# A change to a kernel

A Trainium2 kernel in Tile. Each change is traced through the code before it is run; then its result is given, and at the end why.

## The inputs

From the reference program:

~~~python
D_MODEL = 1024
BATCH = 1
SEQ = 256
DEPTH = 1
N_MEM = 256
EPS = 1e-6
GLA_HEADS = 4
GLA_DK = D_MODEL // 16
GLA_DV = D_MODEL // 8
GLA_RANK = 16
GLA_GATE_NORMALIZER = 16.0
GLA_CHUNK = 64
MOBA_HEADS = 4
MOBA_DH = D_MODEL // 16
MOBA_BLOCK = 256
MOBA_TOPK = 3
MOBA_QBLOCK = 128
MEM_HEADS = 4
MEM_DH = D_MODEL // 16
GLA_QK_W = GLA_HEADS * GLA_DK
GLA_V_W = GLA_HEADS * GLA_DV
MOBA_W = MOBA_HEADS * MOBA_DH
MEM_W = MEM_HEADS * MEM_DH
D_MIX = GLA_V_W + MOBA_W + MEM_W
IN_SPLITS = (GLA_QK_W, GLA_QK_W, GLA_V_W, GLA_V_W, GLA_RANK, MOBA_W, MOBA_W, MOBA_W, MEM_W)
D_IN = sum(IN_SPLITS)
N_GROUPS = 4
EXPERTS_PER_GROUP = 8
N_EXPERTS = N_GROUPS * EXPERTS_PER_GROUP
MOE_TOPK = 2
MOE_FF = D_MODEL // 2
MOE_BLOCK = 128
DEPTH_2 = 2
N_MIXERS = 2
N_ATTN_LAYERS = (DEPTH_2 + 1) // 2
N_SSM_LAYERS = DEPTH_2 // 2
HEAD_DIM = 64
N_HEADS = D_MODEL // (2 * HEAD_DIM)
Q_BLOCK = 128
REL_BUCKETS = 32
REL_MAX_DIST = 128
GROUP_CH = 16
GROUPS = D_MODEL // GROUP_CH
SSM_STATE = 64
def setup_inputs(seed=0):
    out = dict(first_inputs(seed))
    for name, value in second_inputs(seed + 1).items():
        if name != "x":
            out[name + "_2"] = value
    return out
def setup_inputs(seed=0):
    import zlib
    import numpy as np
    out = dict(_drawn_inputs(seed))
    spreads = {}
    factors = {'mem_norm_g': 8.0,
     'gla_out_norm_g': 22.44,
     'moba_q_norm_g': 31.181,
     'moba_k_norm_g': 27.407,
     'mem_q_norm_g': 8.0,
     'mem_k_norm_g': 8.0,
     'b_router_group': 51.615,
     'b_router_expert': 24.718,
     'ssm_lam_re_2': 200.0,
     'ssm_c_re_2': 123.528,
     'ssm_c_im_2': 124.536,
     'ssm_b_glu_2': 64.0,
     'b_gla_gk': 3.259,
     'ffn_norm_g': 7.601,
     'attn_subln_g_2': 43.768,
     'ssm_lam_im_2': 33.328,
     'ssm_log_dt_2': 37.248,
     'ssm_b_re_2': 45.736,
     'ssm_b_im_2': 45.584,
     'norm_g_2': 8.0,
     'attn_lam_2': 8.0,
     'rel_bias_2': 5.897,
     'ple_w_gate_2': 3.753}
    for name, (base, spread) in spreads.items():
        noise = np.random.default_rng([zlib.crc32(name.encode()), seed]).standard_normal(out[name].shape)
        drawn = base * np.exp(spread * noise) if base else spread * noise
        out[name] = jnp.asarray(drawn.astype(out[name].dtype))
    for name, factor in factors.items():
        out[name] = (out[name] * factor).astype(out[name].dtype)
    return out
~~~

## The kernel

This version passes the check below. Parts that the changes do not touch are left out, as marked.

~~~python
import math
from contextlib import nullcontext
import numpy as np
import concourse.bass as bass
from concourse import mybir
F32 = mybir.dt.float32
F32R = mybir.dt.float32r
BF = mybir.dt.bfloat16
I32 = mybir.dt.int32
AF = mybir.ActivationFunctionType
OP = mybir.AluOpType
AX = mybir.AxisListType
P = 128
# ... lines 14 to 16 left out
NE = 32
# ... lines 18 to 26 left out
def _units(w, nk, cols):
    k, c = w.shape
    assert c == cols
# ... lines 30 to 73 left out
def layout(i):
# ... lines 75 to 103 left out
    gu = np.empty((NE, 4, P, 2, 4, 2, P), np.float32)
    gu[..., 0, :] = g.reshape(NE, 4, 2, P, 4, P).transpose(0, 1, 3, 2, 4, 5)
    gu[..., 1, :] = u.reshape(NE, 4, 2, P, 4, P).transpose(0, 1, 3, 2, 4, 5)
    moe = np.empty((NE, 6, P, 2048), np.float32)
    moe[:, :4] = gu.reshape(NE, 4, P, 2048)
    moe[:, 4:] = d.reshape(NE, 4, P, 2, 512).transpose(0, 3, 2, 1, 4).reshape(NE, 2, P, 2048)
# ... lines 110 to 147 left out
    for l in range(2):
        ple.append(_units(i["ple_w_proj_2"][l], 2, 1024))
        wgt = i["ple_w_gate_2"][l]
        for hh in range(2):
            ple.append(_units(np.ascontiguousarray(wgt[:, 512 * hh:512 * hh + 512]), 4, 512))
# ... lines 153 to 175 left out
class Build:
# ... lines 177 to 181 left out
        V = self.nc.vector
# ... lines 183 to 199 left out
        V.scalar_tensor_tensor(t, t, RS_B, t, op0=OP.add, op1=OP.mult)
        V.scalar_tensor_tensor(w, t, RS_C, w, op0=OP.add, op1=OP.mult)
# ... lines 202 to 206 left out
        V.scalar_tensor_tensor(w, t, 1.5, w, op0=OP.add, op1=OP.mult)
        return w
    def squares(self, halves):
        ss = self.sm.tile([P, 2], F32, name="ss2", tag="ss2", bufs=4)
        for h in range(2):
            self.last = self.nc.scalar.activation(self.junk[:, 0:512], halves[h], AF.Square, accum_out=ss[:, h:h + 1])
# ... lines 213 to 234 left out
    def mm3(self, ps, act, ak, w, wk, c0, c1, first, last, pin=lambda i: i):
# ... lines 236 to 238 left out
        pin(nc.tensor.matmul(ps, hi[:, ak, :], whi[:, c0:c1], start=first, stop=False))
        pin(nc.tensor.matmul(ps, hi[:, ak, :], wlo[:, c0:c1], start=False, stop=False))
        pin(nc.tensor.matmul(ps, lo[:, ak, :], whi[:, c0:c1], start=False, stop=last))
# ... lines 242 to 281 left out
    def run(self):
        nc, tc, a = self.nc, self.tc, self.a
        from contextlib import ExitStack
        with ExitStack() as es:
# ... lines 286 to 288 left out
            self.dr = es.enter_context(tc.tile_pool(name="dr", bufs=1, space=bass.MemoryType.DRAM))
# ... lines 290 to 322 left out
    def acc(self, name="acc"):
        return self.ps.tile([P, 512], F32, name=name, tag="acc", bufs=4)
# ... lines 325 to 328 left out
    def block1(self):
# ... lines 330 to 412 left out
        def block(b):
            pss = [self.acc() if b == 1 else self.mmt() for _ in range(2)]
# ... lines 415 to 420 left out
        pss = [self.acc(), self.acc()]
# ... lines 422 to 478 left out
    def block1_out(self):
# ... lines 480 to 483 left out
        pss = [[self.acc(), self.acc()] for _ in range(2)]
        act = [[z[:, :, t * P:(t + 1) * P] for z in self.mix] for t in range(2)]
        def part(t, hh, w, k, first, last):
            self.mm3(pss[t][hh], act[t], k, w, k % 2, hh * 512, hh * 512 + 512, first, last)
        for i, k0 in ((0, 6), (1, 4)):
            w = self.split(ws[i], (2, 1024))
            for k in (k0, k0 + 1):
                for t in range(2):
                    for hh in range(2):
                        part(t, hh, w, k, k == 6, False)
# ... lines 494 to 496 left out
        for t in range(2):
# ... lines 498 to 500 left out
            for k in range(4):
                for hh in range(2):
                    part(t, hh, w[k // 2], k, False, k == 3)
            for hh in range(2):
                c = slice(hh * 512, (hh + 1) * 512)
                xs = self.x[t][:, c]
                nc.vector.tensor_tensor(xs, xs, pss[t][hh], OP.add)
                nc.scalar.activation(pss[t][hh], xs, AF.Square, accum_out=ss[:, hh:hh + 1])
                pt = self.tpt()
                for k in range(4):
                    nc.tensor.transpose(pt[:, k * P:(k + 1) * P], xs[:, k * P:(k + 1) * P], self.ident)
                nc.vector.tensor_copy(xT[:, 4 * hh:4 * hh + 4, :], pt.rearrange("p (a b) -> p a b", a=4))
                for k in range(4 * hh, 4 * hh + 4):
# ... lines 514 to 519 left out
    def prefetch(self, done, rings, eng=None, end=6 * NE):
        while len(self.units) < end:
            n = len(self.units)
            r = "a" if n >= 6 * (NE - 1) else CYCLE[n % len(CYCLE)]
# ... lines 524 to 526 left out
            if len(ring) >= size and ring[-size] >= done + (n == 6 * NE - 1):
# ... lines 528 to 562 left out
    def attn(self, kind, t, vs, dist):
        nc, b1, sm, V = self.nc, self.b1, self.sm, self.nc.vector
# ... lines 565 to 567 left out
        sp = [self.acc("s").rearrange("p (h k) -> p h k", h=2) for _ in range(2)]
# ... lines 569 to 599 left out
        po = self.acc("po")
# ... lines 601 to 612 left out
    def gla_prep(self, qk, lrT, wgk, rx):
# ... lines 614 to 629 left out
        for t in range(2):
            pc = self.acc("pc")
# ... lines 632 to 657 left out
    def gla_state(self, am, v):
        nc, b1, sm, V = self.nc, self.b1, self.sm, self.nc.vector
        mask = self.C("lt").bitcast(I32).unsqueeze(1).to_broadcast([P, 2, P])
        for t in range(2):
            ts_ = slice(t * P, (t + 1) * P)
            for m in range(2):
                r0 = 64 * m
                pa = self.acc("pa")
# ... lines 666 to 687 left out
        nc, b1, sm, V = self.nc, self.b1, self.sm, self.nc.vector
# ... lines 689 to 720 left out
    def moe(self):
        nc, mo = self.nc, self.mo
        tc, L, rs, V = self.tc, self.L, self.rs, self.nc.vector
# ... lines 724 to 773 left out
        V.memset(zero, 0.0)
        nc.tensor.matmul(pg1[:, 0:8 * CAP], zero[:, 0:P], zero, start=True, stop=False, skip_group_check=True)
        pin = tc.keep_in_program_order
        wz = mo.tile([P, 1024], BF, name="wz", tag="yhi", bufs=2)
        V.memset(wz[:, 0:512], 0.0)
        wps = self.acc("warm")
        for t in range(2):
            c = slice(32 * t, 32 * t + 32)
            pin(nc.tensor.matmul(pr[:, c], tri, ob[:, t, :], start=True, stop=t == 0))
            if t:
                pin(nc.tensor.matmul(pr[:, c], one, ob[:, 0, :], start=False, stop=True))
            self.warm(wz[:, 0:512], 2, wps, pin)
            V.scalar_tensor_tensor(pos[:, t, :], pr[:, c], 1.0, ob[:, t, :], op0=OP.add, op1=OP.mult)
            OH = one_hot(0, (t,), OH)
            for k in range(8):
                pin(nc.tensor.matmul(pg1[:, k * CAP:(k + 1) * CAP], self.x[t][:, k * P:(k + 1) * P], OH[:, t, 0, :],
                                     start=False, stop=t == 1, skip_group_check=True))
            if t == 0:
                self.warm(wz[:, 0:512], 7, wps, pin)
        nc.tensor.matmul(pr[:, 64:96], one, ob[:, 0, :], start=True, stop=False)
        nc.tensor.matmul(pr[:, 64:96], one, ob[:, 1, :], start=False, stop=True)
        def gained(dst, src, k0, n):
            V.tensor_tensor(dst, src.rearrange("p (a b) -> p a b", a=4),
                            self.p1("ffn_g")[:, k0:k0 + 4].unsqueeze(2).to_broadcast([P, 4, n]), OP.mult)
        slots, g = T("slots", [2, 32]), T("g", [2, 2])
        def slot_values():
            V.tensor_tensor(g[:, 1, :], mm[:, 1, :], mm[:, 0, :], OP.subtract)
            nc.scalar.activation(g[:, 1, :], g[:, 1, :], AF.Exp)
            V.tensor_scalar(g[:, 0, :], g[:, 1, :], 1.0, None, op0=OP.add)
            V.tensor_tensor(g[:, 0, :], g[:, 0, :], pg, OP.mult)
            V.reciprocal(g[:, 0, :], g[:, 0, :])
            V.tensor_tensor(g[:, 1, :], g[:, 1, :], g[:, 0, :], OP.mult)
            sl4 = self.C("slot4")
            psl = self.tpt("psl")
            ss = mo.tile([P, 4, P], F32, name="sl", tag="yhi", bufs=2)
            gs = mo.tile([P, 4, 2, 32], F32, name="gr", tag="yhi", bufs=2)
            for k in range(2):
                for t in range(2):
                    u, r_ = S("u", [32]), S("r_")
                    V.tensor_tensor(u, pr[:, 32 * t:32 * t + 32], oh[k][:, t, :], OP.mult)
                    V.tensor_reduce(r_, u, AX.X, OP.add)
                    s = ss[:, 2 * k + t]
                    V.tensor_scalar(s, sl4, r_, None, op0=OP.is_equal)
                    gr_ = gs[:, 2 * k + t]
                    V.tensor_scalar(gr_[:, 0, :], oh[k][:, t, :], g[:, k, t:t + 1], None, op0=OP.mult)
                    V.tensor_scalar(gr_[:, 1, :], oh[k][:, t, :], rs[t], None, op0=OP.mult)
                    nc.tensor.matmul(psl[:, 0:64], s, gr_.rearrange("p a e -> p (a e)"), start=k + t == 0, stop=k + t == 2)
            V.tensor_copy(slots, psl[:, 0:64].rearrange("p (a e) -> p a e", a=2))
        xg = mo.tile([P, 8, CAP], F32, name="xg1", tag="ylo", bufs=2)
        for h in range(2):
            gained(xg[:, 4 * h:4 * h + 4, :], pg1[:, 128 * h:128 * h + 128], 4 * h, CAP)
        def gather_steps(oh_of, n, x):
            xg = mo.tile([P, 8, n], F32, name="xg", tag="ylo" if n == CAP else "xg",
                         bufs=2 if n == CAP else 1)
            xt = []
            for half in range(2):
                c = slice(half * 512, half * 512 + 512)
                pt = self.tpt("pgx")
                for t in range(2):
                    nc.tensor.matmul(pt[:n, :], oh_of(t), x[t][:, c], start=t == 0, stop=t == 1)
                xt.append(mo.tile([P, 512], F32, name="xt", tag="yhi", bufs=2))
                if half == 0:
                    nc.scalar.activation(xt[half][:n, :], pt[:n, :], AF.Copy)
                else:
                    V.tensor_copy(xt[half][:n, :], pt[:n, :])
                yield
            for half in range(2):
                pt = self.tpt("pgx")
                for k in range(4):
                    nc.tensor.transpose(pt[:, k * n:(k + 1) * n], xt[half][:n, k * P:(k + 1) * P], self.ident[:n, :n])
                gained(xg[:, 4 * half:4 * half + 4, :], pt[:, 0:4 * n], 4 * half, n)
                yield xg
        def gather(oh_of, n, x):
            for xg in gather_steps(oh_of, n, x):
                pass
            return xg
        def expert(units, xg, s0, ohT, cols, acc, behind=None, mid=None):
            up = self.mmt("up")
            for k in range(8):
                u = units(k // 2).rearrange("p (k j c) -> p k j c", k=2, j=4)
# ... lines 854 to 859 stand in the diff
            hid = sg
            V.scalar_tensor_tensor(hid, up[:, P:256], rcol, sg, op0=OP.mult, op1=OP.mult)
            if behind:
                behind(hid)
            if mid:
                next(mid)
            pt = self.tpt("hidT")
            nc.tensor.transpose(pt[:, 0:P], hid, self.ident)
            hT = mo.tile([P, P], F32, name="hidT", tag="slk", bufs=2)
            V.tensor_copy(hT, pt[:, 0:P])
            if mid:
                next(mid)
            oT = ohT()
            ys = []
            for hh in range(2):
                pd = self.mmt("pd")
                if mid:
                    next(mid)
                u = units(4 + hh).rearrange("p (k c) -> p k c", k=4)
                for j in range(4):
                    nc.tensor.matmul(pd[32 * j:32 * j + 32, :], hT[:, 32 * j:32 * j + 32], u[:, j, :],
                                     start=True, stop=True, skip_group_check=True)
                yhi = mo.tile([P, 512], F32R, name="yhi", tag="yhi", bufs=2)
# ... lines 883 to 896 stand in the diff
                nc.tensor.matmul(po[:, t * P:(t + 1) * P], posb[:, t, e:e + 1].to_broadcast([P, P]), self.identb,
                                 start=True, stop=True)
            oT = mo.tile([P, 256], F32R, name="oT", tag="oT", bufs=1)
            V.tensor_scalar(oT, po[:, 0:256], self.C("slotp"), None, op0=OP.is_equal)
            return oT
        posb = T("posb", [2, 32], BF)
        V.tensor_copy(posb, pos)
        cmax = T("cmax", [1])
        V.tensor_reduce(cmax, pr[:, 64:96], AX.X, OP.max)
        cnt = T("cnt", [32])
        V.tensor_copy(cnt, pr[:, 64:96])
# ... lines 908 to 913 stand in the diff
                for p in self.rstack[::-1]:
                    p.__exit__(None, None, None)
                self.hlB = self.pool("hlB", HL, "right")
                self.hl = self.hlB.__enter__()
            s0 = CAP * (e % 4)
            if e not in (check, check + 1):
                self.prefetch(6 * e, RINGS, None, 6 * check + 13 if e < check else 6 * NE)
            def cols():
                if e == 0:
                    slot_values()
                return slots[:, 1, e:e + 1], slots[:, 0, e:e + 1]
            def behind(hid):
                mark = mo.tile([P, 1], F32, name="mark")
                with tc.issue_after(nc.gpsimd.tensor_copy(mark, hid[:, 0:1]).ins):
                    self.prefetch(6 * e, RINGS, nc.gpsimd)
            def mid():
                for xg_ in gather_steps(lambda t: OH[:, t].rearrange("p e s -> p (e s)"), P, self.x):
                    xgs.append(xg_)
# ... lines 932 to 938 stand in the diff
            elif e % 4 == 3 and e < NE - 1:
                OH = one_hot(e // 4 + 1)
                xg = gather(lambda t: OH[:, t].rearrange("p e s -> p (e s)"), P, self.x)
            if e == check:
                rv = nc.values_load(cnti[0:1, 0:1], min_val=0, max_val=256)
                with tc.If(rv > CAP):
                    self.overflow(cnt, cmax, pos, oh, g, gather, expert)
        for hh in range(2):
            for t in range(2):
                xs = self.x[t][:, hh * 512:(hh + 1) * 512]
                V.tensor_tensor(xs, xs, macc[t][hh], OP.add)
    def overflow(self, cnt, cmax, pos, oh, g, gather, expert):
        nc, tc, a, mo, V = self.nc, self.tc, self.a, self.mo, self.nc.vector
        nr = 256 // CAP
        flag = mo.tile([P, nr, NE], I32, name="flag", tag="OH", bufs=1)
        for r in range(nr):
            V.tensor_scalar(flag[:, r, :], cnt, float(CAP * r) + 0.5, None, op0=OP.is_gt)
        nrt = mo.tile([P, 1], F32, name="nrt")
        nri = mo.tile([P, 1], I32, name="nri")
        V.memset(nrt, 0.0)
        for r in range(nr):
            V.scalar_tensor_tensor(nrt, cmax, float(CAP * r) + 0.5, nrt, op0=OP.is_gt, op1=OP.add)
        V.tensor_copy(nri, nrt)
        Ga = mo.tile([P, 2, NE + 1], F32, name="Ga")
        for t in range(2):
            V.tensor_scalar(Ga[:, t, 0:NE], oh[0][:, t, :], g[:, 0, t:t + 1], None, op0=OP.mult)
            V.scalar_tensor_tensor(Ga[:, t, 0:NE], oh[1][:, t, :], g[:, 1, t:t + 1], Ga[:, t, 0:NE],
                                   op0=OP.mult, op1=OP.add)
            V.tensor_copy(Ga[:, t, NE:NE + 1], self.rs[t])
        xs = self.dr.tile([P, 2048], F32, name="xsave")
        for t in range(2):
            nc.sync.dma_start(xs[:, t * D:(t + 1) * D], self.x[t])
        ec = mo.tile([P, 1], F32, name="ec")
        rc = mo.tile([P, 1], F32, name="rc")
        V.memset(rc, 0.0)
        flat = flag.rearrange("p r e -> p (r e)")
        rounds = nc.values_load(nri[0:1, 0:1], min_val=0, max_val=nr)
        with tc.For_i(1, rounds, 1) as r:
            V.tensor_scalar(rc, rc, float(CAP), None, op0=OP.add)
            V.memset(ec, -1.0)
            with tc.For_i(0, NE, 1) as e:
                V.tensor_scalar(ec, ec, 1.0, None, op0=OP.add)
                fl = nc.values_load(flat[0:1, bass.ds(r * NE + e, 1)], min_val=0, max_val=1)
                with tc.If(fl > 0):
                    sel = mo.tile([P, NE], F32, name="osel")
                    V.tensor_scalar(sel, self.C("w32"), ec, float(-NE), op0=OP.add, op1=OP.add)
                    V.tensor_scalar(sel, sel, 0.0, None, op0=OP.is_equal)
                    ohr, q = [], mo.tile([P, NE], F32, name="oq")
                    pgs = self.mmt("opgs")
                    po = self.tpt("ooh")
                    for t in range(2):
                        pe = mo.tile([P, 1], F32, name=f"ope{t}")
                        V.tensor_tensor(q, sel, pos[:, t, :], OP.mult)
                        V.tensor_reduce(pe, q, AX.X, OP.add)
                        V.tensor_scalar(pe, pe, rc, -1.0, op0=OP.subtract, op1=OP.add)
                        of = mo.tile([P, P], F32, name="ohf", tag="slk", bufs=2)
                        V.tensor_scalar(of, self.C("slot4"), pe, None, op0=OP.is_equal)
                        nc.tensor.matmul(pgs[:, 0:NE + 1], of, Ga[:, t, :], start=t == 0, stop=t == 1)
                        nc.tensor.transpose(po[:, t * P:(t + 1) * P], of, self.ident)
                        ohr.append(of)
                    gcol = mo.tile([P, 1], F32, name="ogc")
                    rcol = mo.tile([P, 1], F32, name="orc")
                    V.tensor_tensor(q, sel, pgs[:, 0:NE], OP.mult)
                    V.tensor_reduce(gcol, q, AX.X, OP.add)
                    V.tensor_copy(rcol, pgs[:, NE:NE + 1])
                    oT = mo.tile([P, 256], F32R, name="ooT", tag="oT", bufs=1)
                    V.tensor_copy(oT, po[:, 0:256])
                    xo = self.load(xs)
                    xg = gather(lambda t: ohr[t][:, 0:CAP], CAP, [xo[:, t * D:(t + 1) * D] for t in range(2)])
                    units = [self.load(a["moe"][bass.ds(e, 1), i].rearrange("o p c -> (o p) c")) for i in range(6)]
                    expert(units.__getitem__, xg, 0, lambda: oT, lambda: (rcol, gcol),
                           lambda t, hh: ((self.mmt if t else self.tpt)("oacc"), True, True))
    att_v, att_qk = (0, 6), (2, 4, 8, 10)
    def block2(self):
        nc, tc, wk = self.nc, self.tc, self.wk
        o2 = self.off["p2"]
        n2 = max(e for _, e in o2.values())
        prm = wk.tile([P, n2], F32, name="prm2")
        nc.gpsimd.dma_start(prm, self.a["p2"])
        def p2(n):
# ... lines 1019 to 1047 left out
    def add_normed(self, t, halves, grow, half=0, last=False):
        nc, tc = self.nc, self.tc
        with self.tc.issue_after(self.last.ins) if t == 1 else nullcontext():
# ... lines 1051 to 1057 left out
        for h in range(2):
            with tc.issue_after(r_) if h and not last else nullcontext():
                w = gained(1) if h else w0
            xs = self.x[t][:, h * 512:h * 512 + 512]
            r_ = nc.vector.scalar_tensor_tensor(xs, w, r, xs, op0=OP.mult, op1=OP.add).ins
            if last:
                nc.sync.dma_start(self.out[t * P:(t + 1) * P, h * 512:h * 512 + 512], xs)
        if not last:
# ... lines 1066 to 1072 left out
    def ffn(self, f, l, n0, hook=None):
# ... lines 1074 to 1082 left out
        acc = [[self.acc() for _ in range(2)] for _ in range(2)]
# ... lines 1084 to 1106 left out
        def out_(j, t):
            if (j, t) not in hid:
                transposed()
            for k in range(2):
                for hh in range(2):
                    self.mm3(acc[t][hh], hid[j, t], k, wout[j], k, hh * 512, hh * 512 + 512,
# ... lines 1113 to 1132 left out
        for j in range(2, NB):
# ... lines 1134 to 1137 left out
            for t in range(2):
                in_(j, t)
                out_(j - 1, t)
                if j == NB - 1:
# ... lines 1142 to 1144 left out
                    self.add_normed(t, acc[t], grow, 1)
            if hook:
                next(hook, None)
    def diff_attn(self):
        nc, wk, a, sm, tc = self.nc, self.wk, self.a, self.sm, self.tc
        V = nc.vector
# ... lines 1151 to 1171 left out
        with self.pool("att") as at:
            oT = [self.act_tiles("oT") for _ in range(2)]
# ... lines 1174 to 1199 left out
            def unit(g, t, t5):
# ... lines 1201 to 1203 left out
                sp = [self.acc("s").rearrange("p (h k) -> p h k", h=2) for _ in range(2)]
# ... lines 1205 to 1223 left out
                pT = self.acc("pT").rearrange("p (h k) -> p h k", h=2)
                sT = at.tile([P, 2, 256], F32, name="sT", tag="sT", bufs=2)
                po = self.acc("po")
# ... lines 1227 to 1248 left out
                self.hilo(oT[t][0][:, 2 * g:2 * g + 2, :], oT[t][1][:, 2 * g:2 * g + 2, :],
# ... lines 1250 to 1269 left out
            for t in range(2):
                acc = [self.mmt() if t == 0 else self.acc() for _ in range(2)]
                for h in range(8):
                    if t == 1 and h == 4:
                        self.ahead()
                    for hh in range(2):
                        self.mm3(acc[hh], oT[t], h, wo, h, hh * 512, hh * 512 + 512, h == 0, h == 7)
                self.add_normed(t, acc, grow)
    def ple_proj(self, l, tiles, ps, pin=lambda i: i):
# ... lines 1279 to 1284 left out
        for t in range(2):
            act = [z[:, :, t * P:(t + 1) * P] for z in (phi, plo)]
            pj.append([])
            for hh in range(2):
                pj[t].append(ps(t))
                for k in range(2):
                    self.mm3(pj[t][hh], act, k, wp, k, hh * 512, hh * 512 + 512, k == 0, k == 1, pin)
        return pj
    def ple(self, l, pj=None):
        nc, a, tc = self.nc, self.a, self.tc
        with tc.tile_pool(name=f"ple{l}", bufs=1) as pp:
            if pj is None:
                pj = self.ple_proj(l, [pp.tile([P, 2, 256], dt_, name=n)
                                       for n, dt_ in (("pT", F32), ("phi", F32R), ("plo", F32R))],
                                   lambda t: self.acc())
# ... lines 1300 to 1302 left out
            for t in range(2):
                for hh in range(2):
                    ps = self.mmt()
                    if t == 1 and hh == 1:
                        self.ahead()
                    sg = self.tmp()
                    n = 256 if (l, t, hh) == (1, 1, 1) else 512
                    for c in (slice(c0, c0 + n) for c0 in range(0, 512, n)):
                        if c.start:
                            ps = self.mmt()
                        for k in range(8):
                            self.mm3(ps[:, c], act[t], k, w[2 * hh + k // 4], k % 4, c.start, c.stop, k == 0, k == 7)
                        nc.scalar.activation(sg[:, c], ps[:, c], AF.Sigmoid, scale=rs[t])
                        p = pj[t][hh][:, c]
# ... lines 1317 to 1319 left out
        V = self.nc.vector
# ... lines 1321 to 1324 left out
        V.tensor_scalar(n, r, 1.4426950408889634, 12582912.0, op0=OP.mult, op1=OP.add)
# ... lines 1326 to 1329 left out
        V.tensor_scalar(q, r, co[8], co[7], op0=OP.mult, op1=OP.add)
# ... lines 1331 to 1334 left out
        V.tensor_scalar(r.bitcast(I32), n, 8388608.0, None, op0=OP.mult)
# ... lines 1336 to 1338 left out
        V = nc.vector
# ... lines 1340 to 1374 left out
        def cmul(dr, di, xr, xi, yr, yi, u, w, V=V):
# ... lines 1376 to 1407 left out
        V.tensor_scalar(WI, WI, sgn, None, op0=OP.mult)
# ... lines 1409 to 1450 left out
    def s5_mats(self):
        nc, a, sp = self.nc, self.a, self.sp
        V = nc.vector
# ... lines 1454 to 1467 left out
        def first(gq):
# ... lines 1469 to 1515 left out
        for gq in range(17):
            cur = first(gq) if gq < 16 else None
# ... lines 1518 to 1521 left out
    def s5(self):
        nc, tc, a, wk = self.nc, self.tc, self.a, self.wk
        V = nc.vector
        with tc.tile_pool(name="ssm", bufs=1) as sp:
# ... lines 1526 to 1588 left out
            for q in range(4):
                po[q] = self.acc("yT")
# ... lines 1591 to 1593 left out
            def out(q, lhs, m, last):
                for k in range(4):
                    for j in range(4):
                        i = 4 * k + j
                        pin(nc.tensor.matmul(po[q][32 * j:32 * j + 32, k * P:(k + 1) * P], lhs(k, j),
                                             m[k // 2][:, i % 8 * P:(i % 8 + 1) * P], start=False, stop=last,
# ... lines 1600 to 1653 left out
            def transposed(hf):
                for tq in range(2):
                    pt = self.acc("yt")
# ... lines 1657 to 1676 left out
            for q in range(4):
# ... lines 1678 to 1684 left out
                if q == 1:
# ... lines 1686 to 1690 left out
                    first = [self.split_half(*w0[i], 512, pin) for i in range(2)]
                if q == 2:
                    first.append(self.split_half(*w0[2], 512, pin))
            first.append(self.split_half(*w0[3], 512, pin))
            w0 = [c for h in first for c in h]
            ps0 = [self.mmt() for _ in range(2)]
            def some(ks, passes, first=False, last=False):
                for t in range(2):
                    todo = [(k, p) for k in ks for p in passes]
                    for k, (x, y) in todo:
                        pin(nc.tensor.matmul(ps0[t], act[t][x][:, k, :], w0[k][y], start=first and (k, (x, y)) == todo[0],
                                             stop=last and (k, (x, y)) == todo[-1]))
            with_hi, with_lo = [(0, 0), (1, 0)], [(0, 1)]
            some((0, 2), with_hi, first=True)
# ... lines 1705 to 1707 left out
            some((1, 3, 5, 7), with_hi + with_lo, last=True)
# ... lines 1709 to 1760 left out
~~~

## The check

Each version is built for the chip and then run in the instruction-level simulator with its race detector on. The run must end, and the outputs must be finite and agree with the reference within bounds. A version can fail by a data race, a semaphore race, a deadlock, NaN or inf, wrong values, a read of memory that it has not written, or a refusal by the build. The simulator fills memory that was never written with NaN and refuses most reads of bytes that still belong to an earlier tile. Tile gives a tile its slot at its first write; tiles of one tag take their slots in the order in which the code first writes them, while other ready work may be reordered; a deadlock over slots is found when the kernel is built.

## Change 1, to the kernel above

~~~diff
--- before.py
+++ after.py
@@ -854,6 +854,9 @@
                 for j in range(4):
                     nc.tensor.matmul(up[32 * j:32 * j + 32, 0:256], xg[:, k, s0:s0 + CAP], u[:, k % 2, j, :],
                                      start=k == 0, stop=k == 7, skip_group_check=True)
+            if self.late:
+                self.late()
+                self.late = None
             rcol, gcol = cols()
             sg = mo.tile([P, P], F32, name="sg", tag="slk", bufs=2)
             nc.scalar.activation(sg, up[:, 0:P], AF.Silu, scale=rcol)
@@ -883,14 +886,19 @@
                 ylo = mo.tile([P, 512], F32R, name="ylo", tag="ylo", bufs=2)
                 self.hilo(yhi, ylo, pd, gcol)
                 ys.append((yhi, ylo))
-            for hh in range(2):
-                for t in range(2):
-                    o, first, last = acc(t, hh)
-                    nc.tensor.matmul(o, oT[:, t * P:(t + 1) * P], ys[hh][0], start=first, stop=False)
-                    nc.tensor.matmul(o, oT[:, t * P:(t + 1) * P], ys[hh][1], start=False, stop=last)
-                    if first and last:
-                        xs = self.x[t][:, hh * 512:(hh + 1) * 512]
-                        V.tensor_tensor(xs, xs, o, OP.add)
+            def add():
+                for hh in range(2):
+                    for t in range(2):
+                        o, first, last = acc(t, hh)
+                        nc.tensor.matmul(o, oT[:, t * P:(t + 1) * P], ys[hh][0], start=first, stop=False)
+                        nc.tensor.matmul(o, oT[:, t * P:(t + 1) * P], ys[hh][1], start=False, stop=last)
+                        if first and last:
+                            xs = self.x[t][:, hh * 512:(hh + 1) * 512]
+                            V.tensor_tensor(xs, xs, o, OP.add)
+            if mid:
+                self.late = add
+            else:
+                add()
         def main_ohT(e):
             po = self.tpt("ohT")
             for t in range(2):
@@ -908,6 +916,7 @@
         cnti = T("cnti", [1], I32)
         V.tensor_copy(cnti, cmax)
         macc = [[self.acc(f"macc{t}{h}") for h in range(2)] for t in range(2)]
+        self.late = None
         check = 27
         for e in range(NE):
             if e == NE - 1:
@@ -932,7 +941,7 @@
                     yield
             xgs = []
             expert(lambda i: self.units[6 * e + i], xg, s0,
-                   lambda: main_ohT(e), cols, lambda t, h: (macc[t][h], e == 0, e == NE - 1),
+                   lambda: main_ohT(e), cols, lambda t, h, e=e: (macc[t][h], e == 0, e == NE - 1),
                    behind if e == check + 1 else None, mid() if e == 0 else None)
             if e == 0:
                 xg = xgs[-1]
~~~

### Trace

1. The hunks, in order.
- Hunk 1: in `expert`, after the `up` matmuls, a pending `self.late` is called and cleared. It touches whatever the pending `add` touches.
- Hunk 2: the scatter matmuls move into a closure `add`. It is deferred when `mid` is set and called at once otherwise. It reads `oT` (tag "oT", bufs 1) and `ys` (tags "yhi" and "ylo", bufs 2 each), and writes `macc` (PSUM tag "acc").
- Hunk 3: `self.late = None` before the expert loop.
- Hunk 4: the `acc` lambda binds `e=e`.

2. Which calls defer. `mid() if e == 0 else None` passes a generator object, which is truthy, for e = 0 only.
- e = 0 stores `add`.
- e = 1 runs it after its 32 `up` matmuls, clears it, and later calls its own `add()` at once.
- e = 2 to 31 find `self.late` as None.
- The call in `overflow`, traced at e = 27, passes no `mid` and also finds None.
- Hunk 3 sets the attribute before the first `expert` call, so the name exists at its first read.

3. Does the deferred closure see the right values? `oT`, `ys` and `acc` are locals of expert 0's frame, and the closure keeps them. When it runs, the loop variable is 1. With `e=e` the lambda still returns `(macc[t][h], True, False)`. The call `acc(t, hh)` passes two arguments, so the default stands. Without hunk 4 the `start` flag would have been lost; hunk 4 preserves it.

4. Flags on `macc`. Program order on each of the four tiles becomes:
- expert 0 hi (`start=True`) and expert 0 lo,
- then expert 1 hi and lo with `start=False`,
- and so on to `stop=True` at e = 31.

Expert 0's pair is still traced before expert 1's `add()`. Each `macc` is a [128, 512] fp32 tile, one full bank. The `start` flags on `up`, `pd` and `pt` belong to other tiles. The Trainium skill, "PSUM — Partial Sum Buffer", states that a first matmul clears written-bits only in the bank holding its output, so those starts cannot disturb `macc`. `first and last` is false for e = 0, so the deferred part contains no write to `self.x`.

5. Slots of tag "yhi" (bufs 2) in expert 0, in trace order:
- `wz`,
- `ss` and `gs` in `slot_values`,
- `xt[0]` at the first `next(mid)`, `xt[1]` at the second,
- `yhi` for hh = 0, `yhi` for hh = 1.

The four `next(mid)` calls match the four yields of `gather_steps`. The third, at hh = 0, transposes `xt[0]`; the fourth transposes `xt[1]`. Each comes before the `yhi` of the same trip and does not depend on it. Both `yhi` tiles now live until the deferred `add`. The next tile of this tag is expert 1's `yhi`, traced after that `add`. The two slots suffice.

6. Slots of tag "ylo" (bufs 2). Which `xg` tiles use it? The line is `tag="ylo" if n == CAP else "xg"`. `CAP` is not printed. The statement `up[32 * j:32 * j + 32, 0:256]` from `xg[:, k, s0:s0 + CAP]` makes it 32.
- The first `xg1` is [128, 8, 32] fp32 in "ylo". Its only readers are expert 0's `up` matmuls.
- `mid` calls `gather_steps(..., P, self.x)` with n = 128, so that tile is tag "xg", bufs 1.

The order in "ylo" is therefore `xg1`, `ylo`(0), `ylo`(1). `ylo`(1) takes the slot of `xg1`, which is free after the `up` matmuls of e = 0. Does expert 1's `up` need a "ylo" slot before the deferred `add`? It reads `xgs[-1]`, the "xg" tile, at `s0 = 32`, columns 32 to 63. Both halves of that tile were written by `gained` in steps three and four of the generator. It allocates nothing in "ylo".

7. Tag "oT" (bufs 1). Expert 0's `oT` is written in `main_ohT(0)` and read by the eight deferred matmuls. Expert 1's `oT = ohT()` is traced after the late call and waits for that release. Can the deferred matmuls wait on anything that waits on the new `oT`? They need the old `oT`, `ys` and the `macc` slots, and none of these depends on expert 1. No cycle forms through this slot.

8. The work that now stands between expert 0's `hilo` and its `add`:
- `xg = xgs[-1]`,
- `self.prefetch(6, RINGS, None, 175)`,
- `up = self.mmt("up")`,
- 32 matmuls.

`up` needs a slot of the `mmt` tag. Its tiles first written in expert 0 are `up`, released by the Silu and the `hid` product, and the two `pd`, released by `hilo`. `hilo` needs only the "yhi" and "ylo" slots of steps 5 and 6, which are free without `add`. The bufs count of `mmt` is left out. Its release chain does not pass through `add`.

9. The weight rings. `prefetch` at e = 1 with `done = 6` may reuse slots of units 0 to 5. Those are read by the `up` and `pd` matmuls of expert 0. The deferred `add` reads no unit, so the meaning of `done` is unchanged. The ring tags are left out. The units that this prefetch loads replace only units whose readers precede them in the trace.

10. First write of `macc`. The four tiles take the four "acc" slots at their first write, which now comes later. Does another "acc" tile get written in between? The printed lines of `expert`, `gather_steps`, `slot_values` and `main_ohT` use `mmt` and `tpt`. The earlier holder `wps` is last used by `self.warm` before the loop. The pools of `pr` and `pg1` are left out. Their last printed readers are `gained`, `slot_values`, `cmax` and `cnt`, all traced before the old position of the scatter, so a later first write only loosens that wait.

11. Neighbours on TensorE and ordering. The stream reads: `pd` matmuls of e = 0, `up` matmuls of e = 1, eight scatter matmuls, then the `hidT` transpose of e = 1. All contract over the full 128 rows. The `up` groups differ in output quadrant, which the PSUM notes of step 4 treat as independent. No row tiles share a bank. The readers of `ys` and `oT` are ordinary traced instructions on live tiles, so Tile adds their read-after-write waits. No manual wait was removed, and the deferred code is outside any `issue_after` or `If` block.

12. Last trips. At e = 27 the `tc.If` body calls `add()` inline, with `first` and `last` both true, which is the old instruction sequence. At e = 31 the group closes with `stop=True`, and the final `V.tensor_tensor(xs, xs, macc[t][hh], OP.add)` reads complete sums. The summation order over experts is unchanged. No tile, dtype or size is new.

13. Weighing. No fault is certain on any schedule. The riskiest new access is the late read of `ys` and `oT` with both "ylo" and "yhi" slots held across expert 1's `up`. The line `tag="ylo" if n == CAP else "xg"` closes it for "ylo", by keeping the gathered `xg` tile out of those slots; step 5 covers "yhi". The stale-variable risk is closed by `e=e`. The remaining risk is a slot deadlock through tags in lines left out. The version is expected to pass.

Verdict before the run: it passes the check (chance of passing: 90 in 100).

### Result

The version passed the check. It also gave the right result on a Trainium2 chip.

## Why change 1 passed

A near version read memory that it had not written, or went out of bounds:

~~~text
RuntimeError: Attempt to read data for psum tensor macc00_1629 (id: 78) accessed memory that's potentially conflicting with
  - acc_1267 (line 324, 
~~~

From that version to this one:

~~~diff
--- before.py
+++ after.py
@@ -942,5 +942,5 @@
             xgs = []
             expert(lambda i: self.units[6 * e + i], xg, s0,
-                   lambda: main_ohT(e), cols, lambda t, h: (macc[t][h], e == 0, e == NE - 1),
+                   lambda: main_ohT(e), cols, lambda t, h, e=e: (macc[t][h], e == 0, e == NE - 1),
                    behind if e == check + 1 else None, mid() if e == 0 else None)
             if e == 0:
~~~

The change holds because the deferred scatter keeps its `start` flag. Expert 0 stores `add` in `self.late`, and the call comes after the `up` matmuls of the next trip, when the loop variable `e` is 1. By Python's rule, a lambda reads an enclosing variable when it is called and a default argument when it is defined. With `lambda t, h, e=e`, the call `acc(t, hh)` still returns `first` true, so each of the four `macc` banks opens with `start=True`. The original kernel needed no binding, since `acc` ran within its own trip.

In the near version `e == 0` is false at the deferred call, so no matmul on `macc` ever carries `start=True`. The first one, at hh = 0 and t = 0, targets `macc00`, the tensor in the message. A matmul without `start` adds onto its destination where the written-bit is set, so it reads bytes that `macc00` has not yet written. The message names `acc_1267` as the tile in conflict, and its line 324 is the `tile` call in `acc`, so it is an earlier tile of tag "acc". The simulator refuses such a read; the message does not name the instruction.

The Trainium skill, "PSUM — Partial Sum Buffer", states that a matmul without the first flag adds onto old data wherever the written-bit is set. On a chip that version would likely give wrong sums with no error (not run).

The trace in hindsight. Step 3 decided it: the closure runs at e = 1, and `e=e` keeps `start`. The 32 `up` matmuls, the four yields and 175 = 6 × 27 + 13 recount correctly. Step 6 inferred `CAP` = 32, which agrees with `gained` splitting 128 columns four ways. Steps 8, 9 and 10 rested on left-out lines: `mmt`, `hilo`, the ring tags, and the pools of `pr` and `pg1`. The successful build settles the slot-deadlock doubt of step 13, and the chip run gave the right result. Step 13 ranked the held slots as riskiest, while the near version broke at the binding.

To carry over. When a change defers traced instructions into a later loop trip through a closure, check which value each captured loop variable has at the call. Check above all those that set `start` and `stop` on a PSUM accumulation.
